# A change to a kernel

A Trainium2 kernel in Tile for eight cores. Each change is traced through the code before it is run; then its result is given, and at the end why.

## The inputs

From the reference program:

~~~python
D_MODEL = 1024
BATCH = 1
SEQ = 1024
DEPTH = 2
N_MIXERS = 4
PLE_DIM = 256
D_FF = 4 * D_MODEL
NORM_EPS = 1e-6
A_HEADS = 8
A_DV = D_MODEL // A_HEADS
A_DQK = A_DV // 2
A_CHUNK = 128
A_SPLITS = (A_HEADS * A_DQK, A_HEADS * A_DQK, D_MODEL, D_MODEL, A_HEADS, A_HEADS)
B_HEADS = 8
B_DK = 128
B_DV = D_MODEL // B_HEADS
B_FDIM = B_HEADS * B_DK
B_CHUNK = 16
B_SPLITS = (B_FDIM, B_FDIM, D_MODEL, D_MODEL)
C_HALF = 2 * D_MODEL
C_GROUPS = 8
C_GROUP_W = C_HALF // C_GROUPS
C_CHUNK = 128
D_RNN = D_MODEL
D_BLOCK_W = 256
D_BLOCKS = D_RNN // D_BLOCK_W
D_CONV = 4
RG_C = 8.0
kernel_name = 'hybrid_mlstm_hgrn2_gmlp_rglru_trunk'
~~~

The reference program's inputs, by name, type and shape, before any split over the cores:

~~~text
x: bfloat16 [1, 1024, 1024]
p: bfloat16 [2, 1, 1024, 256]
norm_gains: bfloat16 [2, 5, 1024]
mlp_w_up: bfloat16 [2, 1024, 4096]
mlp_w_down: bfloat16 [2, 4096, 1024]
ple_w_up: bfloat16 [2, 256, 1024]
ple_w_gate: bfloat16 [2, 1024, 1024]
a_w_in: bfloat16 [1, 1024, 3088]
a_ig_bias: bfloat16 [1, 8]
a_fg_bias: bfloat16 [1, 8]
a_head_gain: bfloat16 [1, 8, 128]
a_w_out: bfloat16 [1, 1024, 1024]
b_w_in: bfloat16 [1, 1024, 4096]
b_lower_bound: bfloat16 [2, 1024]
b_head_gain: bfloat16 [1, 8, 128]
b_w_out: bfloat16 [1, 1024, 1024]
c_w_in: bfloat16 [0, 1024, 4096]
c_ln_gain: bfloat16 [0, 2048]
c_ln_bias: bfloat16 [0, 2048]
c_spatial_w: bfloat16 [0, 8, 128, 128]
c_spatial_b: bfloat16 [0, 8, 128]
c_w_out: bfloat16 [0, 2048, 1024]
d_w_in: bfloat16 [0, 1024, 2048]
d_conv_w: bfloat16 [0, 4, 1024]
d_conv_b: bfloat16 [0, 1024]
d_w_a: bfloat16 [0, 4, 256, 256]
d_b_a: bfloat16 [0, 1024]
d_w_x: bfloat16 [0, 4, 256, 256]
d_b_x: bfloat16 [0, 1024]
d_lambda: bfloat16 [0, 1024]
d_w_out: bfloat16 [0, 1024, 1024]
~~~

## The kernel

This version passes the check below. Parts that the changes do not touch are left out, as marked.

~~~python
import numpy as np
import ml_dtypes
import concourse.bass as bass
import concourse.tile as tile
from concourse import mybir
from concourse.kernels.custom_comms.mesh import tile_mesh_allgather_device
from concourse.libnrt import PhysicalAddress, get_dma_mask_from_physical, logical_to_physical_core_id
AF = mybir.ActivationFunctionType
OP = mybir.AluOpType
AX = mybir.AxisListType
BF = mybir.dt.bfloat16
F32 = mybir.dt.float32
ALL = ("core_a", "core_b", "hbm")
EPS = 1e-6
RG = [list(range(8))]
def input_shard_spec():
    return {
        "x": (None, ALL, None),
        "p": (None, None, ALL, None),
        "mlp_w_up": (None, None, "hbm"),
        "mlp_w_down": (None, "hbm", None),
    }
# ... lines 23 to 48 left out
def _rank_table():
    t = np.zeros((8, 128, 24), np.float32)
    for c in range(8):
        t[c, :, c] = 1.0
        for j in range(8):
            t[c, :, 8 + j] = 0.0 if j < c else -1e30
            t[c, :, 16 + j] = 1.0 if j < c else 0.0
    return t
def kernel(tc, ins, outs):
    nc = tc.nc
    out = outs[0]
    V, S, G, PE = nc.vector, nc.scalar, nc.gpsimd, nc.tensor
# ... lines 61 to 78 left out
    with ctx:
        cp = ctx.enter_context(tc.sbuf_pool(name="cp", bufs=1))
        ap_ = ctx.enter_context(tc.sbuf_pool(name="ap", bufs=1))
        wp = ctx.enter_context(tc.sbuf_pool(name="wp", bufs=7))
        pp = ctx.enter_context(tc.psum_pool(name="pp", bufs=7))
        pd = ctx.enter_context(tc.psum_pool(name="pd", bufs=1))
        def bank(dtype=F32, name="bk"):
            n = 512 if dtype == F32 else 1024
            return pp.tile([128, n], dtype, name=name, tag="bk")
        def act(shape, dtype, tag, bufs=1):
            return ap_.tile(shape, dtype, name=tag, tag=tag, bufs=bufs)
        def mm(out_, lhsT, rhs, start, stop, skip=False):
            return PE.matmul(out_, lhsT, rhs, start=start, stop=stop, skip_group_check=skip)
        from concourse.mybir import DependencyInfo, DependencyClass, DependencyReason
        c_a = cp.tile([128, 384], BF, name="c_a")
        S.dma_start(out=c_a[:], in_=cadram[:, :])
        blb = cp.tile([2, 1024], BF, name="blb")
        S.dma_start(out=blb[:], in_=ins["b_lower_bound"][:, :])
# ... lines 97 to 99 left out
        gr = cp.tile([80, 128], BF, name="gr")
        hr = cp.tile([16, 128], BF, name="hr")
        nc.sync.dma_start(out=gr[:], in_=ins["norm_gains"][:, :, :].rearrange("l n (k c) -> (l n k) c", c=128))
        ident, maskneg = c_a[:, 0:128], c_a[:, 128:256]
        c_b = cp.tile([128, cB.shape[1]], BF, name="c_b")
        lm, lu = c_b[:, 0:1024], c_b[:, 1024:1152]
        low = c_b[:, 1152:1408].rearrange("p (l t) -> p l t", l=4)
        c8 = cp.tile([8, f8.shape[1]], F32, name="c8")
        id8, ones8 = c8[:, 0:8], c8[:, 8:136]
        cb8 = cp.tile([8, b8c.shape[1]], BF, name="cb8")
        delta_t = cb8[:, 0:1024].rearrange("p (h t) -> p h t", h=8)
        selhp_t = cb8[:, 1024:1536].rearrange("p (h t) -> p h t", h=4)
        S.dma_start(out=hr[0:8, :], in_=ins["a_head_gain"][0])
        S.dma_start(out=hr[8:16, :], in_=ins["b_head_gain"][0])
        gb = cp.tile([8, 2], BF, name="gb")
        S.dma_start(out=gb[:, 0:1], in_=ins["a_ig_bias"][0:1, :].rearrange("a h -> h a"))
        S.dma_start(out=gb[:, 1:2], in_=ins["a_fg_bias"][0:1, :].rearrange("a h -> h a"))
        G.dma_start(out=c8[:], in_=f8dram[:, :])
        G.dma_start(out=cb8[:], in_=b8dram[:, :])
        rk = cp.tile([128, 24], F32, name="rk")
        G.dma_start(out=rk[:], in_=rkdram[bass.ds(pid, 1), :, :].rearrange("a p c -> (a p) c"))
# ... lines 121 to 123 left out
        LIM = 4
        def wdma(out_, in_):
            d = nc.sync.dma_start(out=out_, in_=in_)
            if len(wq) >= LIM:
                tc.add_manual_dep(d.ins, wq[-LIM].name, DependencyInfo(DependencyClass.Sync, DependencyReason.DATA), reason="dma window")
            wq.append(d.ins)
        def slab_cols(w, c0, n=512):
            t = wp.tile([128, 4096], BF, name="w", tag="w")
            v = t[:, 0 : 8 * n].rearrange("p (k n) -> p k n", k=8)
            src = w.rearrange("(k p) n -> p k n", p=128)
            for k in range(0, 8, 2):
                wdma(v[:, k : k + 2], src[:, k : k + 2, c0 : c0 + n])
            return v
        def slab_rows(w, r0, nk=4):
            t = wp.tile([128, 4096], BF, name="w", tag="w")
            v = t[:, 0 : nk * 1024].rearrange("p (k n) -> p k n", k=nk)
            src = w[r0 : r0 + nk * 128, :].rearrange("(k p) n -> p k n", p=128)
            for k in range(nk):
                wdma(v[:, k : k + 1], src[:, k : k + 1])
            return v
        ones = cp.tile([128, 128], BF, name="ones")
        V.memset(ones[:], 1.0)
        epsc = cp.tile([128, 2], F32, name="epsc")
        V.memset(epsc[:, 0:1], EPS)
        V.memset(epsc[:, 1:2], EPS * EPS**0.5)
        wz = cp.tile([128, 512], BF, name="wz")
        V.memset(wz[:], 0.0)
        dmy = pd.tile([128, 512], F32, name="dmy", tag="dmy")
        def warm(n, src):
            for _ in range(n):
                PE.matmul(dmy[:, 0 : src.shape[-1]], ones[:], src, start=True, stop=True, skip_group_check=True)
        hT = act([128, 8, 128], F32, "hT")
# ... lines 156 to 158 left out
        gT = cp.tile([128, 96], F32, name="gT")
# ... lines 160 to 163 left out
        gprod = cp.tile([128, 48], F32, name="gprod")
        NEXT = {(0, 1): (0, 2), (0, 4): (1, 0), (1, 1): (1, 2)}
# ... lines 166 to 170 left out
        def gain(l, n):
            return gT[:, (l * 5 + n) * 8 : (l * 5 + n) * 8 + 8]
        def after(a, b):
            tc.add_manual_dep(a.ins, b.ins.name, DependencyInfo(DependencyClass.NoSync, DependencyReason.DATA), reason="order")
        def bc(ap2, n):
            return ap2.unsqueeze(2).to_broadcast([ap2.shape[0], ap2.shape[1], n])
        def bm(ap2, m):
            return ap2.unsqueeze(1).to_broadcast([ap2.shape[0], m, ap2.shape[1]])
        def sumsq(sq3, nk, out_):
            for k in range(nk):
                mm(out_, ones[:], sq3[:, k], k == 0, k == nk - 1)
        def rsq(out_, in_, scale, bias, tmp):
            if bias is None:
                S.activation(tmp, in_, AF.Ln, scale=scale)
            else:
                S.activation(tmp, in_, AF.Ln, bias=bias, scale=scale)
            S.activation(out_, tmp, AF.Exp, scale=-0.5)
        def hsq(want_rt, src=None):
            sq = act([128, 8, 128], BF, "sqh")
            for a in (0, 4):
                S.activation(sq[:, a : a + 4], (hT if src is None else src)[:, a : a + 4], AF.Square)
            ss = bank(name="ss")
            sumsq(sq, 8, ss[:, 0:128])
            if want_rt:
                for k in range(8):
                    mm(ss[:, 128:129], sq[:, k], ones[:, 0:1], k == 0, k == 7)
            return ss
        def rnorm(ss, want_rt=True):
            t1 = act([128, 129], F32, "rbt")
            r = act([128, 129], F32, "rb")
            S.activation(t1[:], ss[:, 0:129], AF.Ln, bias=epsc[:, 0:1], scale=1.0 / 1024)
            S.activation(r[:], t1[:], AF.Exp, scale=-0.5)
            return r[:, 0:128], r[:, 128:129]
        def proj_T(hg, slab, bk, j0=0, halves=(0, 1), ms=range(4)):
            for half in halves:
                for m in ms:
                    for k in range(4 * half, 4 * half + 4):
                        mm(bk[:, m * 128 : (m + 1) * 128], slab[:, k, (j0 + m) * 128 : (j0 + m + 1) * 128], hg[:, k],
                           k == 0 and m == 0, k == 7 and m == 3, skip=True)
        def proj_tok(hg, slab, bk, n=512):
            for k in range(8):
                mm(bk[:, 0:n], hg[:, k], slab[:, k, 0:n], k == 0, k == 7)
        def v4(b):
            return b[:].rearrange("p (m t) -> p m t", m=4)
        def hgold(l, n, behind=None):
            g = act([128, 8, 128], BF, "hgold")
            nxt = NEXT.get((l, n))
            for a in (0, 4):
                if nxt is None:
                    g_ = G.tensor_copy(g[:, a : a + 4], hT[:, a : a + 4])
                else:
                    g_ = G.tensor_tensor(g[:, a : a + 4], hT[:, a : a + 4], bc(gain(*nxt)[:, a : a + 4], 128), OP.mult)
                if behind is not None:
                    after(g_, behind)
            return g
        def finish(l, n, old, yg, ygg, ss, mk_yg=None, q2=None):
            t1 = act([128, 128], F32, "pnt")
            r = act([128, 128], BF, "pnr")
# ... lines 229 to 252 left out
            return hg
        def postnorm(bks, l, n, old, q2=None, fill=None):
            gg = gpo.get((l, n))
            sq = act([128, 8, 128], BF, "sqh")
# ... lines 257 to 259 left out
            def view(b, a0, a1):
                return b[:, 0 : (a1 - a0) * 128].rearrange("p (m t) -> p m t", m=a1 - a0)
# ... lines 262 to 269 left out
            def mk_yg(i):
                return [V.tensor_tensor(yg[:, a0:a1], view(b, a0, a1), bc(gain(l, n)[:, a0:a1], 128), OP.mult)
                        for b, a0, a1 in bks if a0 // 4 == i]
            return finish(l, n, old, yg, ygg, ss, mk_yg if gg is not None else None, q2)
        def sigmoid_steps(e, out_):
            V.tensor_scalar(e, e, 1e18, None, OP.min)
            S.activation(e, e, AF.Ln, bias=1.0)
            S.activation(out_, e, AF.Exp, scale=-1.0)
        def pair_swap(dst, src):
            with tc.collective(replica_groups=RG, shared_outs=[dst], sems=1, alternate_barrier_sems=True) as tcc:
                for arm in tc.SwitchCoreId([mybir.EngineType.Pool], n=256):
                    me = arm.logical
                    peer = logical_to_physical_core_id(me - me % 8 + (me % 8 ^ 1), arm.node_id_4, trn_type="TRN2")
                    pa = PhysicalAddress.from_phys(peer)
                    tcc.remote_dma(dst, src, remote_sem=tcc.sems[0], pid=pa.pnc, routing_id=pa.rid,
                                   dma_engine_mask=get_dma_mask_from_physical(arm.pa.phys, peer))
                tcc.wait_inc(tcc.sems[0], 16, acquire=[dst])
        mlp_mark = []
        def mlp(l, hg, late=None):
# ... lines 289 to 294 left out
            for o, j in ((0, 0), (0, 1), (1, 0), (1, 1), (0, 2), (1, 2), (0, 3), (1, 3)):
# ... lines 296 to 298 left out
                S.activation(rl[:], bk[:], AF.Relu)
                if o == 0 and j == 1:
                    old = act([128, 2, 8, 64], BF, "hgold")
                    for t in range(2):
                        G.tensor_copy(old[:, t], hT[:, :, 64 * t : 64 * t + 64])
                    ss = hsq(False)
                    q2 = act([128, 128], F32, "q2")
                    S.activation(q2[:], ss[:, 0:128], AF.Square, bias=epsc[:, 1:2], scale=EPS**0.5 / 1024)
                mlp_mark.append(V.tensor_tensor(fT[:, o, 4 * j : 4 * j + 4].rearrange("p a t -> p (a t)"), rl[:], rl[:], OP.mult).ins)
            sd = [slab_rows(wd, 512 * j) for j in range(4)]
            if late is not None:
                late()
            pb = act([128, 8, 128], BF, "yT")
            for i in range(2):
                bk = bank(name="dn")
                for k in range(16):
                    for m in range(4):
                        c = (4 * i + m) * 128
                        mm(bk[:, m * 128 : m * 128 + 128], sd[k // 4][:, k % 4, c : c + 128], fT[:, 1, k],
                           k == 0 and m == 0, k == 15 and m == 3, skip=True)
                (S.copy if i == 0 else V.tensor_copy)(pb[:, 4 * i : 4 * i + 4], v4(bk))
            pin = act([128, 8, 128], BF, "b3")
            pair_swap(pin[:], pb[:])
            return old, q2, pin, sd, fT
        def ple_pre(l, done):
            pps = bank(BF, "pps")
            for k in range(2):
                PE.transpose(pps[:, k * 128 : (k + 1) * 128], pt[l][:, k * 128 : (k + 1) * 128], ident)
            pT = act([128, 2, 128], BF, "pT")
            S.copy(pT[:].rearrange("p a t -> p (a t)"), pps[:, 0:256])
            sl = slab_rows(ins["ple_w_up"][l], 0, 2)
            pu = act([128, 2, 8, 64], BF, "pu")
            pug = act([128, 2, 8, 64], BF, "pug")
            pugg = act([128, 2, 8, 64], BF, "pugg") if (l, 4) in gpo else pug
            bks = []
            for i in range(2):
# ... lines 335 to 338 left out
                        mm(bk[:, m * 128 : (m + 1) * 128], sl[:, k, (4 * i + m) * 128 : (4 * i + m + 1) * 128], pT[:, k], k == 0, k == 1)
            def evac():
                for i, bk in enumerate(bks):
                    sl_ = slice(4 * i, 4 * i + 4)
                    src = bk[:].rearrange("p (m t c) -> p m t c", m=4, t=2)
                    def dst(x):
                        return x[:].rearrange("p t m c -> p m t c")[:, sl_]
                    def gb4(g_):
                        return g_[:, sl_].unsqueeze(2).unsqueeze(3).to_broadcast([128, 4, 2, 64])
                    S.copy(dst(pu), src)
                    V.tensor_tensor(dst(pug), src, gb4(gain(l, 4)), OP.mult)
                    if (l, 4) in gpo:
                        V.tensor_tensor(dst(pugg), src, gb4(gpo[(l, 4)]), OP.mult)
                return pu, pug, pugg
            done.append(evac)
        def ple(l, st, pus):
            old3, q2, pin, sd, fT = st
            pu, pug, pugg = pus
            th = [slice(0, 64), slice(64, 128)]
            def sp(tag):
                return act([128, 2, 8, 64], BF, tag)
            sq3, yg3, hb = sp("sqh"), sp("yg"), sp("hg")
            ss3 = bank(name="ss3")
            n0, n1, nr_ = act([128, 128], F32, "pn0"), act([128, 128], F32, "pnt"), act([128, 128], BF, "pnr")
            if l == 0:
                old, sqo = sp("b1"), sp("b6")
            def c4(bk, n=8):
                return bk[:, 0 : n * 64].rearrange("p (m t) -> p m t", m=n)
            def dn_mm(bk, t, a0, a1, ks):
                for k in ks:
                    for m in range(a0, a1):
                        mm(bk[:, (m - a0) * 64 : (m - a0) * 64 + 64], sd[k // 4][:, k % 4, m * 128 : (m + 1) * 128], fT[:, 0, k, th[t]],
                           k == 0 and m == a0, False, skip=True)
            def dn_end(bk, t, a0, a1):
                mm(c4(bk, a1 - a0), ident, pin[:, a0:a1, th[t]], False, True, skip=True)
                src = c4(bk, a1 - a0)
                S.activation(sq3[:, t, a0:a1], src, AF.Square)
                V.tensor_tensor(yg3[:, t, a0:a1], src, bc(gain(l, 3)[:, a0:a1], 64), OP.mult)
            def n_sum(t):
                for k in range(8):
                    mm(ss3[:, th[t]], ones[:], sq3[:, t, k], k == 0, k == 7)
            def n_r(t):
                V.scalar_tensor_tensor(n0[:, th[t]], ss3[:, th[t]], 1.0 / 1024, q2[:, th[t]], OP.mult, OP.add)
                rsq(nr_[:, th[t]], n0[:, th[t]], 1.0, None, n1[:, th[t]])
            def n_hb(t, between=None):
                V.tensor_tensor(yg3[:, t], yg3[:, t], bm(nr_[:, th[t]], 8), OP.mult)
                if between is not None:
                    between()
                V.tensor_tensor(hb[:, t], old3[:, t], yg3[:, t], OP.add)
            def n_hT(t):
                if l == 0:
                    h_ = hT[:, :, th[t]]
                    V.tensor_tensor(h_, h_, yg3[:, t], OP.add)
                    G.tensor_tensor(old[:, t], h_, bc(gain(*NEXT[(0, 4)]), 64), OP.mult)
                    G.tensor_tensor(sqo[:, t], h_, h_, OP.mult)
            dA = bank(name="dn")
            dn_mm(dA, 0, 0, 8, range(16))
            dn_end(dA, 0, 0, 8)
            dB = bank(name="dn")
            dn_mm(dB, 1, 0, 6, range(5))
            n_sum(0)
            n_r(0)
            n_hb(0)
            n_hT(0)
            dn_mm(dB, 1, 0, 6, range(5, 16))
            dn_end(dB, 1, 0, 6)
            dB = bank(name="dn")
            dn_mm(dB, 1, 6, 8, range(16))
            dn_end(dB, 1, 6, 8)
            sl = [slab_cols(ins["ple_w_gate"][l], 512 * i) for i in range(2)]
            sg, sq, yg, z = sp("og"), sp("sqh"), sp("yg"), sp("yT")
            gts = {}
            fl = "p a t -> p (a t)"
            A0, A1, B0, B1 = (0, 0), (0, 1), (1, 0), (1, 1)
            def gate(p, ks=range(8)):
                t, i = p
                if p not in gts:
                    gts[p] = bank(name="gt")
                for k in ks:
                    for m in range(4):
                        mm(gts[p][:, m * 64 : m * 64 + 64], sl[i][:, k, m * 128 : m * 128 + 128], hb[:, t, k],
                           k == 0 and m == 0, k == 7 and m == 3, skip=True)
            def pc(x, p):
                return x[:, p[0], 4 * p[1] : 4 * p[1] + 4]
            def sig(p, step):
                s_ = pc(sg, p)
                if step == 0:
                    S.activation(s_.rearrange(fl), gts[p][:, 0:256], AF.Exp, scale=-1.0)
                elif step == 1:
                    V.tensor_scalar(s_, s_, 1e18, None, OP.min)
                else:
                    S.activation(s_, s_, AF.Ln if step == 2 else AF.Exp, bias=1.0 if step == 2 else 0.0, scale=1.0 if step == 2 else -1.0)
            def prod(p):
                V.tensor_tensor(pc(z, p), pc(sg, p), pc(pu, p), OP.mult)
                V.tensor_tensor(pc(sq, p), pc(z, p), pc(z, p), OP.mult)
            gate(A0, range(3))
            n_sum(1)
            n_r(1)
            gate(A0, range(3, 8))
            sig(A0, 0)
            n_hb(1, lambda: sig(A0, 1))
            gate(A1)
            sig(A1, 0)
            sig(A0, 2)
            sig(A1, 1)
            n_hT(1)
            sig(A0, 3)
            sig(A1, 2)
            prod(A0)
            sig(A1, 3)
            gate(B0)
            gate(B1, range(6))
            ss = bank(name="ssy")
            lr = act([128, 129], F32, "rbt")
            rbf = act([128, 128], BF, "pn2")
            def ysum(t):
                for k in range(8):
                    mm(ss[:, th[t]], ones[:], sq[:, t, k], k == 0 and t == 0, k == 7, skip=True)
            def y_r(t, end=0, between=None):
                S.activation(lr[:, 64 * t : 64 * t + 64 + end], ss[:, 64 * t : 64 * t + 64 + end], AF.Ln, bias=epsc[:, 0:1], scale=1.0 / 1024)
                if between is not None:
                    between()
                S.activation(rbf[:, th[t]], lr[:, th[t]], AF.Exp, scale=-0.5)
            def scaled_y(dst, src, t):
                V.tensor_tensor(dst[:, t], sg[:, t], src[:, t], OP.mult)
            def times_r(x, t, ks=slice(0, 8)):
                V.tensor_tensor(x[:, t, ks], x[:, t, ks], bm(rbf[:, th[t]], ks.stop - ks.start), OP.mult)
            if l == 1:
                fb = [[bank(name="fb") for _ in range(2)] for _ in range(2)]
                ft = [[act([128, 512], BF, f"b{2 * t + i + (3 if t else 0)}") for i in range(2)] for t in range(2)]
                def tok(t, x, first, i):
                    for k in range(4 * i, 4 * i + 4):
                        c = (k % 4) * 128
                        mm(fb[t][i][th[t], c : c + 128], x[:, t, k], ident, first and k == 4 * i, not first and k == 4 * i + 3, skip=True)
                def tok_y(t):
                    for i in range(2):
                        times_r(yg, t, slice(4 * i, 4 * i + 4))
                        tok(t, yg, False, i)
                def store(t, i):
                    (S.copy if i == 0 else V.tensor_copy)(ft[t][i][th[t]], fb[t][i][th[t]])
                sig(B0, 0)
                prod(A1)
                sig(B0, 1)
                ysum(0)
                gate(B1, range(6, 8))
                for i in range(2):
                    tok(0, hb, True, i)
                scaled_y(yg, pug, 0)
                sig(B0, 2)
                y_r(0, between=lambda: sig(B1, 0))
                tok_y(0)
                for i in range(2):
                    tok(1, hb, True, i)
                sig(B0, 3)
                sig(B1, 1)
                sig(B1, 2)
                prod(B0)
                sig(B1, 3)
                store(0, 0)
                store(0, 1)
                prod(B1)
                ysum(1)
                scaled_y(yg, pug, 1)
                y_r(1)
                tok_y(1)
                store(1, 0)
                store(1, 1)
                return ft
            ygg = sp("ygg")
            hy, yy = sp("b7"), sp("b4")
            hg = act([128, 8, 128], BF, "hg")
            abc = bank(name="abc")
            r32 = act([128, 129], F32, "r32")
            def hyp(t):
                G.tensor_tensor(hy[:, t], hT[:, :, th[t]], yg[:, t], OP.mult)
            def squares(t):
                S.activation(yy[:, t], yg[:, t], AF.Square)
            def add_sums(t, *is_):
                for i in is_:
                    x = (sqo, hy, yy)[i]
                    for k in range(8):
                        mm(abc[:, 129 * i + 64 * t : 129 * i + 64 * t + 64], ones[:], x[:, t, k], k == 0 and i == 0 and t == 0, False, skip=True)
                    for k in range(8):
                        mm(abc[th[t], 129 * i + 128 : 129 * i + 129], x[:, t, k], ones[:, 0:1], False, k == 7 and i == 2 and t == 1, skip=True)
            gate(B1, range(6, 8))
            warm(2, wz[:])
            sig(B0, 0)
            prod(A1)
            sig(B0, 1)
            sig(B0, 2)
            sig(B1, 0)
            scaled_y(yg, pug, 0)
            hyp(0)
            sig(B0, 3)
            sig(B1, 1)
            sig(B1, 2)
            ysum(0)
            add_sums(0, 0)
            warm(3, wz[:])
            scaled_y(ygg, pugg, 0)
            prod(B0)
            sig(B1, 3)
            add_sums(1, 0)
            y_r(0)
            prod(B1)
            squares(0)
            ysum(1)
            for t in range(2):
                for k in range(8):
                    mm(ss[th[t], 128:129], sq[:, t, k], ones[:, 0:1], False, k == 7, skip=True)
            scaled_y(yg, pug, 1)
            hyp(1)
            y_r(1)
            scaled_y(ygg, pugg, 1)
            times_r(ygg, 0)
            times_r(ygg, 1)
            for t in range(2):
                V.tensor_tensor(hg[:, :, th[t]], old[:, t], ygg[:, t], OP.add)
            S.activation(lr[:, 128:129], ss[:, 128:129], AF.Ln, bias=epsc[:, 0:1], scale=1.0 / 1024)
            S.activation(r32[:], lr[:], AF.Exp, scale=-0.5)
            squares(1)
            warm(2, sg[:, 1].rearrange(fl))
            add_sums(0, 1, 2)
            u = act([128, 129], F32, "h2")
            def late_sums():
                add_sums(1, 1, 2)
                A, B, C = (abc[:, 129 * i : 129 * i + 129] for i in range(3))
                V.tensor_tensor(u[:], C, r32[:], OP.mult)
                V.scalar_tensor_tensor(u[:], B, 2.0, u[:], OP.mult, OP.add)
                V.tensor_tensor(u[:], u[:], r32[:], OP.mult)
                V.tensor_tensor(u[:], u[:], A, OP.add)
            def update(step):
                for t in range(2):
                    if step == 0:
                        times_r(yg, t)
                    else:
                        V.tensor_tensor(hT[:, :, th[t]], hT[:, :, th[t]], yg[:, t], OP.add)
            return hg, update, u, late_sums
        W = ins["a_w_in"][0]
        ins_wo0 = ins["a_w_out"][0]
        order = tc.manual_schedule(engines={mybir.EngineType.PE, mybir.EngineType.Pool, mybir.EngineType.DVE, mybir.EngineType.Activation})
        order.__enter__()
        hg = act([128, 8, 128], BF, "hg")
        sq = act([128, 8, 128], BF, "sqh")
        for i in range(2):
            V.tensor_tensor(hg[:, 4 * i : 4 * i + 4], xv[i], bc(gain(0, 0)[:, 4 * i : 4 * i + 4], 128), OP.mult)
            S.activation(sq[:, 4 - 4 * i : 8 - 4 * i], xv[1 - i], AF.Square)
        lbo = act([128, 2, 1024], F32, "Alo")
        lb, oml = lbo[:, 0], lbo[:, 1]
        lbk = [bank(name="lbk") for _ in range(2)]
        for i in range(2):
            mm(lbk[i][:], c_a[0:2, 256:384], blb[:, 512 * i : 512 * i + 512], True, True)
        ss = bank(name="ss")
        warm(1, wz[:])
        for i, k in enumerate((4, 5, 6, 7, 0, 1, 2, 3)):
            mm(ss[:, 0:128], ones[:], sq[:, k], i == 0, i == 7)
        for k in range(8):
            mm(ss[:, 128:129], sq[:, k], ones[:, 0:1], k == 0, k == 7)
        gbk = bank(name="gbk")
        wg = wp.tile([128, 8, 16], BF, name="wg", tag="wg", bufs=1)
        nc.sync.dma_start(out=wg[:], in_=W.rearrange("(k p) n -> p k n", p=128)[:, :, 3072:3088], allow_slow_non_contiguous=True)
        for g in range(2):
            for k in range(8):
                mm(gbk[0:8, g * 128 : (g + 1) * 128], wg[:, k, 8 * g : 8 * g + 8], hg[:, k], k == 0, k == 7)
        rb, rt = rnorm(ss)
        for a in (0, 4):
            S.copy(hT[:, a : a + 4], xv[a // 4])
        PE.transpose(gps[:, 96:112], hr[:], ident[0:16, 0:16])
        V.tensor_copy(gT[:, 80:96], gps[:, 96:112])
        slk = slab_cols(W, 512)
        kbk = bank(name="kbk")
        proj_tok(hg, slk, kbk)
        def r8(tag, n=128):
            return act([8, n], F32, "r8" + tag)
        gb32 = cp.tile([8, 2], F32, name="gb32")
        V.tensor_copy(gb32[:], gb[:])
        zg = act([8, 2, 128], F32, "zg")
        V.tensor_tensor(zg[:], gbk[0:8, 0:256].rearrange("p (a t) -> p a t", a=2), bm(rb[0:8, :], 2), OP.mult)
        li, fzb, nab, e8, lf = r8("li"), r8("fz"), r8("na"), r8("e"), r8("lf")
        V.tensor_scalar(fzb[:], zg[:, 1], gb32[:, 1:2], None, OP.add)
        V.scalar_tensor_tensor(nab[:], fzb[:], -1.0, fzb[:], OP.mult, OP.min)
        S.activation(e8[:], nab[:], AF.Exp)
        S.activation(e8[:], e8[:], AF.Ln, bias=1.0)
        V.tensor_scalar(li[:], zg[:, 0], gb32[:, 0:1], None, OP.add)
        V.scalar_tensor_tensor(lf[:], fzb[:], 0.0, e8[:], OP.min, OP.subtract)
        b8, a8, A8 = r8("b"), r8("a"), r8("A")
        V.tensor_tensor_scan(b8[:], ones8, lf[:], 0.0, OP.mult, OP.add)
        V.tensor_tensor(a8[:], li[:], b8[:], OP.subtract)
        V.tensor_tensor_scan(A8[:], a8[:], a8[:], -3e38, OP.max, OP.max)
        sp = act([8, 2], F32, "sp")
        V.tensor_copy(sp[:, 0:1], b8[:, 127:128])
        V.tensor_copy(sp[:, 1:2], A8[:, 127:128])
        spall = act([8, 8, 2], F32, "spall")
        tile_mesh_allgather_device(tc, spall[:], sp[:], "R p f -> S p R f", replica_groups=RG, stream="small")
        wk8, nA = r8("wk"), act([8, 1], F32, "nA")
        V.tensor_scalar(nA[:], A8[:, 127:128], -1.0, None, OP.mult)
        kb = act([128, 512], BF, "b7")
        S.activation(kb[:], kbk[:], AF.Copy, scale=rt)
        S.activation(wk8[:], a8[:], AF.Exp, bias=nA[:])
        for i in range(2):
            S.activation(lb[:, 512 * i : 512 * i + 512], lbk[i][:], AF.Exp)
        va = act([128, 8, 132], BF, "va")
        G.memset(va[:, :, 128:129], 1.0)
        slv = [slab_cols(W, 1024 + 512 * i) for i in range(2)]
        vbs = [bank(name="vb0"), bank(name="vb1")]
        tps = bank(name="tps")
        proj_tok(hg, slv[0], vbs[0])
        PE.transpose(tps[:, 0:8], wk8[:], id8)
        PE.transpose(tps[:, 8:16], a8[:], id8)
        kTb = bank(BF, "kTb")
        for hp in range(4):
            PE.transpose(kTb[:, hp * 128 : hp * 128 + 128], kb[:, hp * 128 : hp * 128 + 128], ident)
        proj_tok(hg, slv[1], vbs[1])
        for i in range(2):
            S.activation(va[:, 4 * i : 4 * i + 4, 0:128], v4(vbs[i]), AF.Copy, scale=rt)
        wkr = act([128, 8], F32, "wkr")
        V.tensor_scalar(wkr[:], tps[:, 0:8], rt, None, OP.mult)
        aT = act([128, 8], F32, "aT")
        V.tensor_copy(aT[:], tps[:, 8:16])
        kw = act([128, 8, 64], BF, "b0")
        V.tensor_tensor(kw[:], kbk[:].rearrange("p (h d) -> p h d", h=8), bc(wkr[:], 64), OP.mult)
        kT = act([128, 4, 128], BF, "b3")
# ... lines 661 to 708 left out
        def rows(bk, g, x8, stop):
            for hh in range(4):
                mm(bk[:, hh * 128 : hh * 128 + 128], delta_t[:, 2 * hh + g], x8, hh == 0, stop and hh == 3, skip=True)
# ... lines 712 to 734 left out
        for e, j in ((G, 4), (V, 0), (G, 5), (V, 1), (G, 6)):
            e.tensor_tensor(qwj[:, j], qw[:], bc(wpc[:, :, j], 128), OP.mult)
            if e is V and j < 2:
                V.tensor_tensor(PT[j][:].rearrange("p a t -> p (a t)"), sbs[j][:], exs[j][:], OP.mult)
        og = act([128, 8, 128], BF, "og")
# ... lines 740 to 743 left out
        def gate_scale(i):
            V.tensor_tensor(ts_[i][:], v4(gbs[i]), bm(rb, 4), OP.mult)
        def gate_tail(i, step):
            sg_ = og[:, 4 * i : 4 * i + 4]
            if step == 0:
                S.activation(sg_, ts_[i][:], AF.Exp, scale=-1.0)
            elif step == 1:
                V.tensor_scalar(sg_, sg_, 1e18, None, OP.min)
            else:
                S.activation(sg_, sg_, AF.Ln, bias=1.0)
                S.activation(sg_, sg_, AF.Exp, scale=-1.0)
        u4 = uall[:].rearrange("p j (a t) -> p j a t", a=4)
        nj = act([128, 4, 8], F32, "nj")
        nst = act([128, 4], F32, "nst")
        nb = act([128, 4, 128], BF, "b7")
        Ds = [act([128, 512], F32, "D", bufs=2) for _ in range(2)]
        yT = act([128, 8, 128], BF, "yT")
        sqn = [act([128, 512], BF, "sqn", bufs=2) for _ in range(2)]
        nr = act([128, 8, 128], BF, "yg")
        t1 = [act([128, 512], F32, "lnt", bufs=2) for _ in range(2)]
        rh = [act([128, 4, 128], BF, "rh", bufs=2) for _ in range(2)]
        nbs, dbs, ebs, mbs = [None] * 2, [None] * 2, [None] * 2, [None] * 2
        def own(g):
            nbs[g] = bank(name="nb_")
            for hh in range(4):
                mm(nbs[g][:, hh * 128 : hh * 128 + 128], va[:, 2 * hh + g, 0:128], PT[g][:, hh], hh == 0, False, skip=True)
        def den(g, step):
            if step == 0:
                ebs[g] = bank(name="eb")
                rows(ebs[g], g, em2[:], True)
            elif step == 1:
                dbs[g] = bank(name="db")
                mm(dbs[g][:], ones[:], PT[g][:].rearrange("p a t -> p (a t)"), True, False, skip=True)
            elif step == 2:
                for hh in range(4):
                    mm(dbs[g][:, hh * 128 : hh * 128 + 128], nb[hv[g], hh], qw[hv[g], hh], False, hh == 3, skip=True)
            elif step == 3:
                S.activation(Ds[g][:], dbs[g][:], AF.Square)
            else:
                V.tensor_tensor(Ds[g][:], Ds[g][:], ebs[g][:], OP.max)
        def inter(g):
            for j in (0, 4, 1, 5, 6, 2, 3):
                for hh in range(4):
                    mm(nbs[g][:, hh * 128 : hh * 128 + 128], u4[hv[g], j, hh, 0:128], qwj[hv[g], j, hh], False,
                       hh == 3 and j == 3, skip=True)
            S.activation(sqn[g][:], nbs[g][:], AF.Square)
        def gained(g):
            V.tensor_tensor(nr[:, g::2], v4(nbs[g]), bc(gT[:, 80 + g : 88 : 2], 128), OP.mult)
        def normed(g, q):
            n_ = nr[:, 4 * q + g : 4 * q + 4 : 2]
            V.tensor_tensor(n_, n_, rh[g][:, 2 * q : 2 * q + 2], OP.mult)
        def head_sum(g):
            mbs[g] = bank(name="mb")
            mm(mbs[g][:], ones[:], sqn[g][:], True, True)
        def head_norm(g):
            V.scalar_tensor_tensor(Ds[g][:], Ds[g][:], 128 * EPS, mbs[g][:], OP.mult, OP.add)
        def norm_r(g, q, step):
            c = slice(256 * q, 256 * q + 256)
            if step == 0:
                S.activation(t1[g][:, c], Ds[g][:, c], AF.Ln, scale=1.0 / 128)
            else:
                S.activation(rh[g][:].rearrange("p a t -> p (a t)")[:, c], t1[g][:, c], AF.Exp, scale=-0.5)
        def gate_out(g):
            V.tensor_tensor(yT[:, 4 * g : 4 * g + 4], nr[:, 4 * g : 4 * g + 4], og[:, 4 * g : 4 * g + 4], OP.mult)
        bks = []
        WO = ((0, 4), (4, 6), (6, 8))
        def w_out_half(i, hf, ms=None):
            a0, a1 = WO[i]
            ms = range(a0, a1) if ms is None else ms
            if hf == 0 and ms[0] == a0:
                bks.append((bank(name=f"wo{i}"), a0, a1))
            for m in ms:
                for k in range(4 * hf, 4 * hf + 4):
                    c = (m - a0) * 128
                    mm(bks[i][0][:, c : c + 128], swo[m // 4][:, k, (m % 4) * 128 : (m % 4 + 1) * 128], yT[:, k],
                       m == a0 and k == 0, m == a1 - 1 and k == 7, skip=True)
        gbs[0] = bank(name="ob")
        den(0, 0)
        den(1, 0)
        proj_T(hg, slo[0], gbs[0], halves=(0,))
        own(0)
        own(1)
        den(0, 1)
        den(1, 1)
        proj_T(hg, slo[0], gbs[0], halves=(1,))
        V.tensor_tensor(nj[:], u4[:, :, :, 128].rearrange("p j a -> p a j"), wpc[:], OP.mult)
        V.tensor_reduce(nst[:], nj[:], AX.X, OP.add)
        V.tensor_copy(nb[:], bc(nst[:], 128))
        for j in (2, 3):
            V.tensor_tensor(qwj[:, j], qw[:], bc(wpc[:, :, j], 128), OP.mult)
        den(0, 2)
        den(1, 2)
        gate_scale(0)
        den(0, 3)
        gate_tail(0, 0)
        den(1, 3)
        den(0, 4)
        gate_tail(0, 1)
        den(1, 4)
        inter(0)
        inter(1)
        gate_tail(0, 2)
        gbs[1] = bank(name="ob")
        head_sum(0)
        proj_T(hg, slo[1], gbs[1], halves=(0,), ms=(0, 1))
# ... lines 849 to 852 left out
        proj_T(hg, slo[1], gbs[1], halves=(0,), ms=(2, 3))
        gained(1)
        proj_T(hg, slo[1], gbs[1], halves=(1,))
# ... lines 856 to 869 left out
        gate_tail(1, 2)
        warm(3, sqn[1][:])
        warm(2, nr[:, 0:4].rearrange("p a t -> p (a t)"))
        w_out_half(0, 0)
        gate_out(1)
# ... lines 875 to 878 left out
        order.__exit__(None, None, None)
        old = hgold(0, 1)
        ld = [nc.sync.dma_start(out=pt[l][:], in_=ins["p"][l, 0]) for l in range(2)]
        for d in ld:
            tc.add_manual_dep(d.ins, wq[-1].name, DependencyInfo(DependencyClass.NoSync, DependencyReason.DATA), reason="late load")
        def late_loads():
            ld = [nc.sync.dma_start(out=c_b[:], in_=cbdram[:, :])]
            for d in ld:
                tc.add_manual_dep(d.ins, wq[-1].name, DependencyInfo(DependencyClass.NoSync, DependencyReason.DATA), reason="late load")
        fin = []
        hg = postnorm(bks, 0, 1, old, fill=lambda: ple_pre(0, fin))
        pu0 = fin[0]()
        st = mlp(0, hg, late_loads)
        lbi = V.tensor_scalar(lb, lb, 1e18, None, OP.min)
        tc.add_manual_dep(lbi.ins, mlp_mark[-1].name, DependencyInfo(DependencyClass.NoSync, DependencyReason.DATA), reason="late")
        S.activation(lb, lb, AF.Ln, bias=1.0)
        S.activation(lb, lb, AF.Exp, scale=-1.0)
        S.activation(oml, lb, AF.Identity, scale=-1.0, bias=1.0)
        order = tc.manual_schedule(engines={mybir.EngineType.PE, mybir.EngineType.Pool, mybir.EngineType.DVE, mybir.EngineType.Activation})
        order.__enter__()
        hg, update, h2, late_sums = ple(0, st, pu0)
        W = ins["b_w_in"][0]
        cs2 = [slice(0, 512), slice(512, 1024)]
        slz = [slab_cols(W, 1024 + 512 * i) for i in range(2)]
        zbs = [bank(name="zb0"), None]
        for k in range(8):
            mm(zbs[0][:], hg[:, k], slz[0][:, k], k == 0, k == 7)
            if k == 1:
                late_sums()
        rb, rt = rnorm(h2)
        zbs[1] = bank(name="zb1")
        proj_tok(hg, slz[1], zbs[1])
        nrt = act([128, 1], F32, "nrt")
        S.activation(nrt[:], rt, AF.Copy, scale=-1.0)
        lf = act([128, 1024], BF, "b0")
        key = act([128, 1024], BF, "b1")
        kw = act([128, 1024], BF, "b2")
        va = act([128, 1024], BF, "va")
        es = [act([128, 512], F32, "D", bufs=2) for _ in cs2]
        l1s = [act([128, 512], F32, "lnt", bufs=2) for _ in cs2]
        l2s = [act([128, 512], F32, "ogt", bufs=2) for _ in cs2]
        sgs = [act([128, 512], BF, "rl", bufs=2) for _ in cs2]
        exs = [act([128, 512], BF, "sqn", bufs=2) for _ in cs2]
        eos = [act([128, 512], F32, "eo", bufs=2) for _ in cs2]
        slv = [slab_cols(W, 2048 + 512 * i) for i in range(2)]
        vbs = [bank(name="vb1"), bank(name="vb0")][::-1]
        slq = [slab_cols(W, 512 * g) for g in range(2)]
        def sig_head(i):
            S.activation(es[i][:], zbs[i][:], AF.Exp, scale=nrt[:])
            V.tensor_scalar(es[i][:], es[i][:], 1e18, None, OP.min)
            V.tensor_tensor(l2s[i][:], es[i][:], lb[:, cs2[i]], OP.mult)
            G.tensor_tensor(eos[i][:], es[i][:], oml[:, cs2[i]], OP.mult)
        def sig_l1(i):
            S.activation(l1s[i][:], es[i][:], AF.Ln, bias=1.0)
        def sig_l2(i):
            S.activation(l2s[i][:], l2s[i][:], AF.Ln, bias=1.0)
            V.tensor_tensor(lf[:, cs2[i]], l2s[i][:], l1s[i][:], OP.subtract)
        sig_head(0)
# ... lines 937 to 941 left out
        for i in range(2):
            S.activation(sgs[i][:], l1s[i][:], AF.Exp, scale=-1.0)
        proj_tok(hg, slv[0], vbs[0])
        for k in range(4):
            mm(vbs[1][:], hg[:, k], slv[1][:, k], k == 0, False)
        xus = []
        for i, cs in enumerate(cs2):
            V.tensor_tensor(key[:, cs], eos[i][:], sgs[i][:], OP.mult)
            xus.append(bank(name="xu"))
            mm(xus[i][:], lu, lf[:, cs], True, True)
            S.activation(exs[i][:], xus[i][:], AF.Exp)
        S.activation(va[:, cs2[0]], vbs[0][:], AF.Copy, scale=rt)
        gs = bank(name="gs")
        for h in range(8):
            mm(gs[:, h : h + 1], lf[:, h * 128 : h * 128 + 128], ones[:, 0:1], True, True)
        g1 = act([128, 8], F32, "g1")
        for k in range(4, 8):
            mm(vbs[1][:], hg[:, k], slv[1][:, k], False, k == 7)
        V.tensor_copy(g1[:], gs[:, 0:8])
        for i, cs in enumerate(cs2):
            V.tensor_tensor(kw[:, cs], key[:, cs], exs[i][:], OP.mult)
        V.tensor_scalar(va[:, cs2[1]], vbs[1][:], rt, None, OP.mult)
        update(0)
        gall = act([128, 8, 8], F32, "gall")
        tile_mesh_allgather_device(tc, gall[:], g1[:], "R p f -> S p R f", replica_groups=RG, stream="small")
        qT = act([128, 8, 128], BF, "b4")
        kT = act([128, 8, 128], BF, "b3")
        Es = []
        def decays(g, units):
            if len(Es) == g:
                Es.append(act([128, 4, 8, 128], BF, f"E{g}" if g else "E"))
            for u in units:
                hh, q = u // 2, u % 2
                h = 4 * g + hh
                eb = bank(name="eb")
                mm(eb[:], lf[:, h * 128 : h * 128 + 128], lm[:, 512 * q : 512 * q + 512], True, True)
                S.activation(Es[g][:, hh, 4 * q : 4 * q + 4].rearrange("p a t -> p (a t)"), eb[:], AF.Exp)
        decays(0, (0, 1))
        qbs = [bank(name="qb0"), None]
        proj_T(hg, slq[0], qbs[0], halves=(0,))
# ... lines 982 to 989 left out
        tile_mesh_allgather_device(tc, uall[:], up[:], "R p f -> S p R f", replica_groups=RG)
        Ahi = act([128, 8, 128], BF, "b7")
        G.memset(Ahi[:], 0.0)
        gm, dl = act([128, 8, 8], F32, "gm"), act([128, 8, 8], F32, "dl")
# ... lines 994 to 1005 left out
        proj_T(hg, slq[0], qbs[0], halves=(1,))
# ... lines 1007 to 1012 left out
        X = act([128, 7, 8, 128], BF, "X")
# ... lines 1014 to 1016 left out
        def vw(ap3, side, n):
            return ap3.rearrange("p h (b two n) -> p h b two n", two=2, n=n)[:, :, :, side]
        def half(ap2, n):
            return ap2.rearrange("p (b two n) -> p b two n", two=2, n=n)[:, :, 1]
        def scaled(g):
            hs = slice(4 * g, 4 * g + 4)
            for l in (6, 5, 4, 3, 2, 1, 0):
                n = 1 << l
                for side, src in ((0, kT), (1, qT)):
                    e = V if side == 0 or l < 4 else G
                    e.tensor_tensor(vw(X[:, l, hs], side, n), vw(Es[g][:, :, l], side, n), vw(src[:, hs], side, n), OP.mult)
            V.tensor_tensor(qg[:, hs], Es[g][:, :, 7], qT[:, hs], OP.mult)
# ... lines 1029 to 1056 left out
        def masked(todo):
            for a, b, c in todo:
                V.tensor_tensor(a, b, c, OP.mult)
# ... lines 1060 to 1063 left out
        def gate_head(i):
            gbs.append(bank(name="ob"))
            proj_T(hg, slo[i], gbs[i])
        def gate_scale(i):
            V.tensor_tensor(ts_[i][:], v4(gbs[i]), bm(rb, 4), OP.mult)
        def gate_tail(i, step):
            sg_ = og[:, 4 * i : 4 * i + 4]
            if step == 0:
                S.activation(sg_, ts_[i][:], AF.Exp, scale=-1.0)
            elif step == 1:
                V.tensor_scalar(sg_, sg_, 1e18, None, OP.min)
            elif step == 2:
                S.activation(sg_, sg_, AF.Ln, bias=1.0)
            else:
                S.activation(sg_, sg_, AF.Exp, scale=-1.0)
                og_last.append(G.tensor_tensor(sg_, sg_, ts_[i][:], OP.mult))
        obs = []
        og_last = []
        def intra(g):
            ob = bank(name="oh")
            obs.append(ob)
            for hh in range(4):
                h = 4 * g + hh
                o_ = ob[:, hh * 128 : hh * 128 + 128]
                vh = va[:, h * 128 : h * 128 + 128]
                mm(o_, vh, Ahi[:, h], hh == 0, False, skip=True)
                mm(o_, vh, Adg[:, h], False, False, skip=True)
                for l in range(4):
                    n = 1 << l
                    mm(half(o_, n), vh, Alo[:, l, h].rearrange("p (b n) -> p b n", n=n), False, False, skip=True)
        def weigh(e, g, *js):
            for j in js:
                uj = uall[:, j].rearrange("p (h t) -> p h t", h=8)
                if e is S:
                    for h in range(4 * g, 4 * g + 4):
                        S.activation(uj[:, h], uj[:, h], AF.Copy, scale=dj[:, j, h : h + 1])
                else:
                    e.tensor_tensor(uj[:, 4 * g : 4 * g + 4], uj[:, 4 * g : 4 * g + 4], bc(dj[:, j, 4 * g : 4 * g + 4], 128), OP.mult)
# ... lines 1102 to 1107 left out
        def inter(g):
            for j in (0, 4, 5, 1, 2, 6, 3):
                for hh in range(4):
                    h = 4 * g + hh
                    mm(obs[g][:, hh * 128 : hh * 128 + 128], uall[:, j, h * 128 : h * 128 + 128], qg[:, h], False, hh == 3 and j == 3, skip=True)
            S.activation(sqn[g][:], obs[g][:], AF.Square)
        def gated(g):
            for hh in range(4):
                h = 4 * g + hh
                V.scalar_tensor_tensor(ng[g][:, hh], v4(obs[g])[:, hh], gT[:, 88 + h : 89 + h], og[:, h], OP.mult, OP.mult)
        def head_norm(g):
            mbs[g] = bank(name="mb")
            mm(mbs[g][:], ones[:], sqn[g][:], True, True)
            rsq(rh[g][:].rearrange("p a t -> p (a t)"), mbs[g][:], 1.0 / 128, epsc[:, 0:1], lt[g][:])
            V.tensor_tensor(yT[:, 4 * g : 4 * g + 4], ng[g][:], rh[g][:], OP.mult)
        swo = [slab_cols(ins["b_w_out"][0], 512 * i) for i in range(2)]
        bks = []
        def w_out_half(i, hf, ms=None):
            a0, a1 = WO[i]
            ms = range(a0, a1) if ms is None else ms
            if hf == 0 and ms[0] == a0:
                bks.append((bank(name=f"wo{i}"), a0, a1))
            for m in ms:
                for k in range(4 * hf, 4 * hf + 4):
                    c = (m - a0) * 128
                    mm(bks[i][0][:, c : c + 128], swo[m // 4][:, k, (m % 4) * 128 : (m % 4 + 1) * 128], yT[:, k],
                       m == a0 and k == 0, m == a1 - 1 and k == 7, skip=True)
# ... lines 1135 to 1176 left out
        old = hgold(1, 1, behind=og_last[-1])
        fin = []
        hg = postnorm(bks, 1, 1, old, fill=lambda: ple_pre(1, fin))
# ... lines 1180 to 1185 left out
        rv = [[act([128, 2, 4, 512], BF, "E"), act([128, 2, 4, 512], BF, "E1")], [act([128, 4, 512], BF, "X"), act([128, 4, 512], BF, "agA")],
              [wp.tile([128, 4, 512], BF, name="w", tag="w") for _ in range(2)]]
# ... lines 1188 to 1221 left out
~~~

## The check

Each version is built for the chip and then run in the instruction-level simulator with its race detector on. The run must end, and the outputs must be finite and agree with the reference within bounds. A version can fail by a data race, a semaphore race, a deadlock, NaN or inf, wrong values, a read of memory that it has not written, or a refusal by the build. The simulator fills memory that was never written with NaN and refuses most reads of bytes that still belong to an earlier tile. Tile gives a tile its slot at its first write; tiles of one tag take their slots in the order in which the code first writes them, while other ready work may be reordered; a deadlock over slots is found when the kernel is built. The race detector takes semaphore waits and drains, with what follows from them, as order. Queue order serves between TensorE's matmuls and transposes, except in the row-tile case below; on another engine it does not order a compute instruction's write after an earlier compute instruction's read, whatever the distance. It also counts as data races, when nothing orders them, two engines on one PSUM bank and 32-partition quadrant, reads included; two matmuls from different row tiles of one tiling mode into one bank and quadrant; and two Pool instructions in which different Q7 cores both read or both write the same 16 partitions, the cores being counted from each operand's start partition. A wait on an engine's compute instruction covers its earlier compute instructions. Most reads of SBUF or PSUM bytes last written under another tensor's name are refused, padding included.

## Change 1, to the kernel above

~~~diff
--- before.py
+++ after.py
@@ -361,7 +361,7 @@
             ss3 = bank(name="ss3")
             n0, n1, nr_ = act([128, 128], F32, "pn0"), act([128, 128], F32, "pnt"), act([128, 128], BF, "pnr")
             if l == 0:
-                old, sqo = sp("b1"), sp("b6")
+                old = sp("b1")
             def c4(bk, n=8):
                 return bk[:, 0 : n * 64].rearrange("p (m t) -> p m t", m=n)
             def dn_mm(bk, t, a0, a1, ks):
@@ -390,7 +390,6 @@
                     h_ = hT[:, :, th[t]]
                     V.tensor_tensor(h_, h_, yg3[:, t], OP.add)
                     G.tensor_tensor(old[:, t], h_, bc(gain(*NEXT[(0, 4)]), 64), OP.mult)
-                    G.tensor_tensor(sqo[:, t], h_, h_, OP.mult)
             dA = bank(name="dn")
             dn_mm(dA, 0, 0, 8, range(16))
             dn_end(dA, 0, 0, 8)
@@ -428,8 +427,10 @@
                     V.tensor_scalar(s_, s_, 1e18, None, OP.min)
                 else:
                     S.activation(s_, s_, AF.Ln if step == 2 else AF.Exp, bias=1.0 if step == 2 else 0.0, scale=1.0 if step == 2 else -1.0)
-            def prod(p):
+            def prod(p, between=None):
                 V.tensor_tensor(pc(z, p), pc(sg, p), pc(pu, p), OP.mult)
+                if between is not None:
+                    between()
                 V.tensor_tensor(pc(sq, p), pc(z, p), pc(z, p), OP.mult)
             gate(A0, range(3))
             n_sum(1)
@@ -504,74 +505,48 @@
                 store(1, 0)
                 store(1, 1)
                 return ft
-            ygg = sp("ygg")
-            hy, yy = sp("b7"), sp("b4")
+            ygg, hn, sqn_ = sp("ygg"), sp("b6"), sp("b7")
             hg = act([128, 8, 128], BF, "hg")
-            abc = bank(name="abc")
-            r32 = act([128, 129], F32, "r32")
-            def hyp(t):
-                G.tensor_tensor(hy[:, t], hT[:, :, th[t]], yg[:, t], OP.mult)
-            def squares(t):
-                S.activation(yy[:, t], yg[:, t], AF.Square)
-            def add_sums(t, *is_):
-                for i in is_:
-                    x = (sqo, hy, yy)[i]
-                    for k in range(8):
-                        mm(abc[:, 129 * i + 64 * t : 129 * i + 64 * t + 64], ones[:], x[:, t, k], k == 0 and i == 0 and t == 0, False, skip=True)
-                    for k in range(8):
-                        mm(abc[th[t], 129 * i + 128 : 129 * i + 129], x[:, t, k], ones[:, 0:1], False, k == 7 and i == 2 and t == 1, skip=True)
+            def norm_y(t, e):
+                e.tensor_tensor(yg[:, t], yg[:, t], bm(rbf[:, th[t]], 8), OP.mult)
+                e.tensor_tensor(hn[:, t], hb[:, t], yg[:, t], OP.add)
             gate(B1, range(6, 8))
             warm(2, wz[:])
             sig(B0, 0)
-            prod(A1)
-            sig(B0, 1)
+            prod(A1, lambda: sig(B0, 1))
             sig(B0, 2)
             sig(B1, 0)
+            sig(B0, 3)
             scaled_y(yg, pug, 0)
-            hyp(0)
-            sig(B0, 3)
             sig(B1, 1)
             sig(B1, 2)
             ysum(0)
-            add_sums(0, 0)
             warm(3, wz[:])
-            scaled_y(ygg, pugg, 0)
-            prod(B0)
+            prod(B0, lambda: scaled_y(ygg, pugg, 0))
             sig(B1, 3)
-            add_sums(1, 0)
             y_r(0)
             prod(B1)
-            squares(0)
+            norm_y(0, G)
             ysum(1)
-            for t in range(2):
-                for k in range(8):
-                    mm(ss[th[t], 128:129], sq[:, t, k], ones[:, 0:1], False, k == 7, skip=True)
+            scaled_y(ygg, pugg, 1)
+            y_r(1)
             scaled_y(yg, pug, 1)
-            hyp(1)
-            y_r(1)
-            scaled_y(ygg, pugg, 1)
             times_r(ygg, 0)
             times_r(ygg, 1)
             for t in range(2):
                 V.tensor_tensor(hg[:, :, th[t]], old[:, t], ygg[:, t], OP.add)
-            S.activation(lr[:, 128:129], ss[:, 128:129], AF.Ln, bias=epsc[:, 0:1], scale=1.0 / 1024)
-            S.activation(r32[:], lr[:], AF.Exp, scale=-0.5)
-            squares(1)
+            norm_y(1, V)
+            for t in range(2):
+                S.activation(sqn_[:, t], hn[:, t], AF.Square)
+            warm(2, wz[:])
             warm(2, sg[:, 1].rearrange(fl))
-            add_sums(0, 1, 2)
-            u = act([128, 129], F32, "h2")
-            def late_sums():
-                add_sums(1, 1, 2)
-                A, B, C = (abc[:, 129 * i : 129 * i + 129] for i in range(3))
-                V.tensor_tensor(u[:], C, r32[:], OP.mult)
-                V.scalar_tensor_tensor(u[:], B, 2.0, u[:], OP.mult, OP.add)
-                V.tensor_tensor(u[:], u[:], r32[:], OP.mult)
-                V.tensor_tensor(u[:], u[:], A, OP.add)
+            u = bank(name="ss")
+            def late_sums(t):
+                for k in range(8):
+                    mm(u[:, th[t]], ones[:], sqn_[:, t, k], k == 0, k == 7)
             def update(step):
                 for t in range(2):
-                    if step == 0:
-                        times_r(yg, t)
-                    else:
+                    if step == t:
                         V.tensor_tensor(hT[:, :, th[t]], hT[:, :, th[t]], yg[:, t], OP.add)
             return hg, update, u, late_sums
         W = ins["a_w_in"][0]
@@ -818,11 +793,11 @@
                     mm(bks[i][0][:, c : c + 128], swo[m // 4][:, k, (m % 4) * 128 : (m % 4 + 1) * 128], yT[:, k],
                        m == a0 and k == 0, m == a1 - 1 and k == 7, skip=True)
         gbs[0] = bank(name="ob")
-        den(0, 0)
-        den(1, 0)
         proj_T(hg, slo[0], gbs[0], halves=(0,))
         own(0)
         own(1)
+        den(0, 0)
+        den(1, 0)
         den(0, 1)
         den(1, 1)
         proj_T(hg, slo[0], gbs[0], halves=(1,))
@@ -903,13 +878,20 @@
         zbs = [bank(name="zb0"), None]
         for k in range(8):
             mm(zbs[0][:], hg[:, k], slz[0][:, k], k == 0, k == 7)
-            if k == 1:
-                late_sums()
-        rb, rt = rnorm(h2)
+            if k in (2, 5):
+                late_sums(k // 5)
+        rbt, rb_ = act([128, 129], F32, "rbt"), act([128, 129], F32, "rb")
+        S.activation(rbt[:, 0:128], h2[:, 0:128], AF.Ln, bias=epsc[:, 0:1], scale=1.0 / 1024)
+        S.activation(rb_[:, 0:128], rbt[:, 0:128], AF.Exp, scale=-0.5)
+        rb, rt = rb_[:, 0:128], rb_[:, 128:129]
         zbs[1] = bank(name="zb1")
-        proj_tok(hg, slz[1], zbs[1])
+        for k in range(8):
+            mm(zbs[1][:], hg[:, k], slz[1][:, k], k == 0, k == 7)
+            if k == 2:
+                PE.transpose(h2[:, 128:129], rb_[0:1, 0:128], id8[0:1, 0:1])
         nrt = act([128, 1], F32, "nrt")
-        S.activation(nrt[:], rt, AF.Copy, scale=-1.0)
+        V.tensor_scalar(nrt[:], h2[:, 128:129], -1.0, None, OP.mult)
+        V.tensor_copy(rt, h2[:, 128:129])
         lf = act([128, 1024], BF, "b0")
         key = act([128, 1024], BF, "b1")
         kw = act([128, 1024], BF, "b2")
~~~

### Trace

1. Hunks in order.
- `old = sp("b1")`: `sqo` (tag "b6") is gone.
- `n_hT`: the Pool product into `sqo` is gone.
- `prod(p, between=None)`: a callback runs between its two DVE products.
- The `l == 0` tail of `ple`: `hy`, `yy`, `abc`, `r32` and the column sums are gone. `hn` (tag "b6"), `sqn_` (tag "b7"), `norm_y(t, e)`, a bank `u`, `late_sums(t)` and a new `update` come in.
- First mixer: `den(0, 0)` and `den(1, 0)` move behind `own(1)`, which reorders first writes under tag "bk".
- Second mixer: `late_sums` at k 2 and 5, `rnorm` written out, a PE transpose into `h2[:, 128:129]`, and two DVE reads of it.

2. `sqo` removal. Its readers were `add_sums` only, and those are deleted too. The `l == 1` branch returns before that code. No reader remains.

3. `prod(A1, lambda: sig(B0, 1))`. `sig(B0, 0)` on ScalarE precedes it, and `sig(B0, 1)` clamps `sg` at t=1, i=0, while `prod(A1)` reads t=0, i=1. These are disjoint slices. `prod(B0, lambda: scaled_y(ygg, pugg, 0))` reads `sg[:, 0]`, finished by `sig(A0, 3)` and `sig(A1, 3)`. Its own `pc(sg, B0)` is finished by `sig(B0, 3)`, now earlier. Closed.

4. Are sums read before being written? `y_r(0)` and `y_r(1)` use `end=0`, so `lr` and `ss` are read only in columns 0:128. Column 128 of `ss` lost its writer, and its readers, the `lr[:, 128:129]` lines, are gone too. Closed.

5. `norm_y(0, G)`: `yg[:, 0] *= rbf`, then `hn[:, 0] = hb[:, 0] + yg[:, 0]`. All operands are SBUF, which Pool may use. `yg[:, 0]` comes from `scaled_y(yg, pug, 0)`, `rbf` from `y_r(0)`. The second Pool instruction reads what the first wrote on the same partitions, so each core meets its own data, and Tile still places the semaphores. The value is the new residual in bf16, since `n_hb` made `hb = old3 + yg3`. Nothing wrong there by itself.

6. Who owns the bytes of `hb` at each read? The line is `sq3, yg3, hb = sp("sqh"), sp("yg"), sp("hg")`, and `sp(tag)` is `act([128, 2, 8, 64], BF, tag)`, with `bufs=1`. The tail keeps `hg = act([128, 8, 128], BF, "hg")`, same tag, same one slot. Both are 2048 bytes per partition. So `hg` can take its slot, at its first write, only once every access to `hb` is over.

7. First write of `hg`: the loop `for t in range(2): V.tensor_tensor(hg[:, :, th[t]], old[:, t], ygg[:, t], OP.add)`. In the passing kernel, the last read of `hb` was `gate(B1, range(6, 8))`, on PE, ahead of that loop. That read also stood after the `tile()` call of `hg`, so the call itself does not end `hb`.

8. Now the last reads of `hb` in the changed version, in written order:
- `gate(B1, range(6, 8))`: PE, reads `hb[:, 1]`, before the loop.
- `norm_y(0, G)`: Pool, reads `hb[:, 0]`, before the loop.
- the loop, trip t=0: DVE, first write of `hg`, needs the slot.
- the loop, trip t=1: DVE.
- `norm_y(1, V)`: DVE, `e.tensor_tensor(hn[:, t], hb[:, t], yg[:, t], OP.add)`, reads `hb[:, 1]`, after the loop.

The write of `hg` therefore needs an instruction written after it on the same engine.

9. Could that later read be pulled ahead? `norm_y(1, V)` has no data dependence on `hg`; it needs `yg[:, 1]`, `rbf` and `hb`. A free scheduler could run it first. But `ple(0, st, pu0)` is called right after `order = tc.manual_schedule(engines={... DVE ...})` and `order.__enter__()`, so DVE is named among the engines whose order is manual, i.e. the written order. Trip t=0 then stands at the head of DVE waiting for the slot; the slot waits for `norm_y(1, V)`; that stands behind trip t=0. The cycle closes within one queue. Pool and PE cannot break it, because neither performs that read.

10. Is there another slot under that tag? `ap_` is opened with `bufs=1`, `act` defaults to `bufs=1`, and neither call passes more. No second slot.

11. The remaining places. `u` is a bank; `late_sums(0)` at k=2 (2 // 5 = 0) and `late_sums(1)` at k=5 write columns 0:64 and 64:128, each a complete group; the second start clears bits, not data, as the Trainium skill's PSUM page says. They interleave with the open group of `zbs[0]`, a different bank.

12. The transpose. `rb_[0:1, 0:128]` against `id8[0:1, 0:1]` gives [128, 1] fp32 into an fp32 bank, the same dtype as `PE.transpose(tps[:, 0:8], wk8[:], id8)`. It needs `rb_`, which needs the Ln read of `h2`, so PE and ScalarE do not meet in the bank. The two DVE reads depend on the transpose. Row 0 of `rb_` holds the token factors, so column `rt` is right.

13. `den` reorder. `ob`, two `nb_`, two `eb` and two `db` make 7 live banks, as before; `eb` is read only at `den(g, 4)`, later. With slots taken from a free pool, the later `mb` and `ob` find freed banks (`db` after step 3 and the Ds maximum's `eb`, `ob` after `gate_scale(0)`). No fault is seen there.

14. `update(step)`: the `yg` factor is already applied by `norm_y`, and `step == t` adds one half each. `update(0)` is printed; the other call falls in left-out lines.

15. Weighing. Races, values and unwritten reads all closed on the printed lines. One fault remains, independent of timing: the first write of `hg` on DVE waits for the release of `hb`, whose last read is a later DVE instruction under a manual order. The forecast is a slot deadlock found when the kernel is built.

Verdict before the run: it deadlocks (chance of passing: 5 in 100).

### Result

The version deadlocked.

~~~text
concourse.bass_interp.DeadlockException: Deadlock detected!
Tile hg_2331 (needed by I-2387, InstTensorTensor from kernel.py::537) is waiting for a slot of tag 'hg' (without tag= or offset=, a tile's tag is its name) of pool 'ap' (bufs=1); all of that tag's slots are held by hg_1873.
Tile w_2728 (needed by I-2729, InstDMACopy from kernel.py::126) is waiting for a slot of tag 'w' (without tag= or offset=, a tile's tag is its name) of pool 'wp' (bufs=7); all of that tag's slots are held by w_2398, w_2403, w_2466, w_2471, w_2478, w_2483, w_2723.
If the tiles on a line above must be live at the same time, raise bufs= for their tag or give some of them another tag.
Core 0, ins I-2388, InstTensorTensor from kernel.py::537 deadlocked waiting for instruction I-2387, InstTensorTensor from kernel.py::537 to start in instruction I-2388
Core 0, ins I-2389, InstTensorTensor from kernel.py::511 deadlocked waiting for instruction I-2388, InstTensorTensor from kernel.py::537 to start in instruction I-2389
Core 0, ins I-2390, InstTensorTensor from kernel.py::512 deadlocked waiting for instruction I-2389, InstTensorTensor from kernel.py::511 to complete in instruction I-2390
Core 0, ins I-2392, InstActivation from kernel.py::540 deadlocked waiting for instruction I-2390, InstTensorTensor from kernel.py::512 to complete in instruction I-2392
Core 0, ins I-2409, InstMatmult from kernel.py::91 deadlocked waiting for instruction I-2388, InstTensorTensor from kernel.py::537 to complete in instruction I-2409
Core 0, ins I-2409, InstMatmult from kernel.py::91 deadlocked waiting for instruction I-2387, InstTensorTensor from kernel.py::537 to complete in instruction I-2409
Core 0, ins I-2410, InstMatmult from kernel.py::91 deadlocked waiting for instruction I-2409, InstMatmult from kernel.py::91 to start in instruction I-2410
Core 0, ins I-2411, InstMatmult from kernel.py::91 deadloc
~~~

## Trying a fix

Steps 6 to 9 already found this fault. The message agrees: `hg_2331`, first written by I-2387 at line 537, waits for the slot of `hg_1873`, which is `hb`. I-2390 at line 512 is the `hn` addition of `norm_y(1, V)`, still behind I-2387.

~~~diff
--- before.py
+++ after.py
@@ -534,7 +534,7 @@
             times_r(ygg, 0)
             times_r(ygg, 1)
+            norm_y(1, V)
             for t in range(2):
                 V.tensor_tensor(hg[:, :, th[t]], old[:, t], ygg[:, t], OP.add)
-            norm_y(1, V)
             for t in range(2):
                 S.activation(sqn_[:, t], hn[:, t], AF.Square)
~~~

Every read of `hb` now stands before the first write of `hg`, and `norm_y(1, V)` needs only `yg`, `rbf` and `hb`, all written earlier. No tile is added, so space is unchanged. The wait for tag 'w' is likely a consequence, since matmul I-2409 waits for `hg`. What remains are faults that the deadlock hid, in the transpose into `h2`, the bank order after the moved `den` calls, or the left-out call of `update`; a pass is likely. Chance of passing: 84 in 100.

The patched version passed the check.

The run confirms that the cycle is gone and that the check finds no second fault behind it; the patched version was not run on a chip. The patch cures the fault for the check and keeps every line of the change. It gives up the place of the two `hg` additions ahead of `norm_y(1, V)`: on DVE they now follow two more instructions. A second slot for tag "hg" would be another place, if the space allows; no run tested it.

## Why change 1 failed

A tile takes its slot at its first write, as stated with the check, and with `bufs=1` that write needs every access to the earlier tile of the tag to be over. Under `tc.manual_schedule` DVE keeps the written order, so a read of the old tile on DVE, placed behind the first write of the new one there, can never come first.

In the passing kernel the last read of `hb`, `gate(B1, range(6, 8))`, stood before the loop and ran on PE.

On a chip. The build stops while the instructions are being ordered, so no program exists and nothing reaches a chip.

The trace in hindsight. Steps 6 to 10 hold and decided it. Recounted: 2 x 8 x 64 x 2 = 2048 bytes, and 8 x 128 x 2 = 2048; the stretch of step 13 holds one `ob`, two `nb_` (from `own`), and two `eb` and two `db` (from `den`), which is 7.

Step 13 rests partly on left-out lines about which earlier banks are still held, and step 14 on an unprinted second call of `update`. The patched version keeps both changes, so its result settles them for the simulator, along with the transpose of step 12 and the Pool pair of step 5.

To carry over. When a change adds an access to an old tile, find the first write of the tile that needs its slot, which with one slot is the next tile of its tag. On a manually ordered engine, an access to the old tile written after that first write on the same engine closes a cycle. So does an access on another engine that waits, through data or queue order, for that first write.
